# A change to a kernel

A Trainium2 kernel in raw Bass. Each change is traced through the code before it is run; then its result is given, and at the end why.

## The inputs

From the reference program:

~~~python
D_MODEL = 1024
BATCH = 1
SEQ = 256
DEPTH = 1
RET_HEADS = 8
RET_DK = 64
RET_DV = 128
RET_CHUNK = 128
ROPE_BASE = 10000.0
SB_HEADS = 8
SB_DH = 64
SB_BLOCK = 128
PEER_HEADS = 8
N_KEYS = 128
N_EXPERTS = N_KEYS * N_KEYS
PEER_TOPK = 16
PEER_DKEY = 256
PEER_CHUNK = 128
EPS = 1e-6
RET_QK = RET_HEADS * RET_DK
RET_V = RET_HEADS * RET_DV
SB_W = SB_HEADS * SB_DH
IN_SIZES = (RET_QK, RET_QK, RET_V, RET_V, SB_W, SB_W, SB_W, D_MODEL, D_MODEL)
IN_WIDTH = sum(IN_SIZES)
D_MIX = D_MODEL
ATTN_HEADS = 8
ATTN_HD = 64
ATTN_W = ATTN_HEADS * ATTN_HD
MOBA_BLOCK = 256
MOBA_TOPK = 3
Q_BLOCK = 128
REC_HEADS = 4
REC_DK = 128
REC_DV = 128
REC_W = REC_HEADS * REC_DK
REC_VW = REC_HEADS * REC_DV
REC_CHUNK = 64
PEER_NKEYS = 128
PEER_N = PEER_NKEYS * PEER_NKEYS
PEER_TOKEN_BLOCK = 128
NORM_EPS = 1e-6
IN_WIDTHS = [ATTN_W, ATTN_W, ATTN_W, REC_W, REC_W, REC_VW, REC_VW]
IN_COLS = sum(IN_WIDTHS)
IN_SPLITS = [int(c) for c in np.cumsum(IN_WIDTHS)[:-1]]
def setup_inputs(seed=0):
    out = dict(first_inputs(seed))
    for name, value in second_inputs(seed + 1).items():
        if name != "x":
            out[name + "_2"] = value
    return out
def setup_inputs(seed=0):
    import zlib
    import numpy as np
    out = dict(_drawn_inputs(seed))
    spreads = {}
    factors = {'ret_q_norm': 3.087,
     'ret_k_norm': 3.537,
     'ret_group_norm': 3.331,
     'sb_q_norm': 4.626,
     'sb_k_norm': 4.966,
     'rec_norm_g_2': 3.239,
     'norm2_g_2': 5.721}
    for name, (base, spread) in spreads.items():
        noise = np.random.default_rng([zlib.crc32(name.encode()), seed]).standard_normal(out[name].shape)
        drawn = base * np.exp(spread * noise) if base else spread * noise
        out[name] = __import__('jax').numpy.asarray(drawn.astype(out[name].dtype))
    for name, factor in factors.items():
        out[name] = (out[name] * factor).astype(out[name].dtype)
    return out
~~~

## The kernel

This version passes the check below. Parts that the changes do not touch are left out, as marked.

~~~python
from contextlib import ExitStack
import numpy as np
import concourse.bass as bass
from concourse import mybir
P = 128
F32 = mybir.dt.float32
F16 = mybir.dt.float16
F32R = mybir.dt.float32r
U32 = mybir.dt.uint32
ALU = mybir.AluOpType
ACT = mybir.ActivationFunctionType
AX = mybir.AxisListType
D = 1024
S = 256
TT = S // P
KC = D // P
EPS = 1e-6
HEADS = 8
HD = 64
RDV = 128
REC_H = 4
TOPK = 16
NKEY = 128
SLOT = 1024
SC = 256
KH = SLOT // SC
HALVES = KC // KH
RING = 4
# ... lines 29 to 34 left out
IN1_SLOTS, IN2_SLOTS = slots_of(IN1), slots_of(IN2)
# ... lines 36 to 49 left out
ORDER = [("in1", HALVES * len(IN1_SLOTS)), ("ret", HALVES * 4), ("sb", 4), ("out1", HALVES * 4), ("q1", Q_TILES),
         ("u1", E_TILES), ("v1", E_TILES), ("in2", HALVES * len(IN2_SLOTS)), ("out2", HALVES * 4), ("q2", Q_TILES),
         ("u2", E_TILES), ("v2", E_TILES)]
FIRST, N_SLOTS = {}, 0
for _name, _n in ORDER:
    FIRST[_name] = N_SLOTS
    N_SLOTS += _n
assert all(FIRST[_k] % RING == 0 for _k in ("q1", "u1", "v1", "in2", "q2", "u2", "v2")) and N_SLOTS % RING == 0
NORM_PARTS = (1, 4, 2, 4, 2)
NORM_GROUPS = (((0, 2),), ((0, 2),), ((0, 1), (1, 2)), ((0, 2),), ((0, 1), (1, 2)))
NORM_AT = [sum(len(g) for g in NORM_GROUPS[:k]) for k in range(5)]
# ... lines 61 to 67 stand in the diff
        steps.append(("proj", s))
        for i in range(4):
            if s == HEADNORM[i]:
                steps.append(("headnorm", i))
            if s == HEADNORM[i] + (4 if i < 2 else 3):
# ... lines 73 to 87 left out
    steps = []
# ... lines 89 to 117 left out
def block_program(nc, weights, const1, const2, gains, keys_in, x, out):
    with ExitStack() as ctx:
        def sb(name, shape, dt=F32):
            return ctx.enter_context(nc.sbuf_tensor(name, shape, dt))
        def over_at(name, base, at, shape, dt=F32):
            return nc.alloc_sbuf_tensor_at(name, shape, dt, offset=offset_of[base] + at)
        def sem(name):
            return ctx.enter_context(nc.semaphore(name))
        offset_of = {}
        def placed(name, shape, dt=F32):
            offset_of[name] = nc.sbuf_base
            return sb(name, shape, dt)
        ring = sb("ring", [P, RING, SLOT])
        whi = sb("whi", [P, RING, SLOT], F32R)
        wlo = sb("wlo", [P, RING, SLOT], F32R)
        act = placed("act", [P, NKEY, S])
        xres = sb("xres", [P, TT, D])
        hhi = sb("hhi", [P, KC, S], F32R)
        hlo = sb("hlo", [P, KC, S], F32R)
        ident = sb("ident", [P, P])
        iota = sb("iota", [P, NKEY], F16)
        iota16 = sb("iota16", [P, TOPK])
# ... lines 140 to 145 stand in the diff
        qT = work[:, 2048:3072].rearrange("p (b c t) -> p b c t", b=2, c=2)
        cand = work[:, 3072:3840].rearrange("p (b k) -> p b k", b=3)
        idx = work[:, 3840:4352].rearrange("p (t h c k) -> p t h c k", t=TT, h=HEADS, c=2).bitcast(U32)
        top = work[:, 4352:4608].rearrange("p (t h k) -> p t h k", t=TT, h=HEADS)
        pos = work[:, 4608:4864].rearrange("p (t h k) -> p t h k", t=TT, h=HEADS).bitcast(U32)
        scale = work[:, 5120:5376].rearrange("p (t c) -> p t c", t=TT)
# ... lines 152 to 174 left out
        raw1 = {}
        for n, _, w in IN1:
            raw1[n], at = carve(at, TT, w)
        tmpA, at = carve(at, TT, 512)
        tmpB_at = at
        tmpB, at = carve(at, TT, 512)
        headsT1 = {}
        headsT_at = at
        for n in ("rq", "rk", "sq", "sk"):
            headsT1[n], at = carve(at, HEADS // 2, S)
        c1, at = carve(at, const1.shape[1])
        retm, at = carve(at, 2, 384)
        rety, _ = carve(TT * D, TT, HEADS, RDV)
        sbt, at = carve(at, 2, 6, 384)
# ... lines 189 to 194 stand in the diff
        sblo = over_at("sblo", "act", 4 * headsT_at, [P, HEADS // 2, S], F32R)
        cc = 0
        def col(n, *shape):
# ... lines 198 to 202 left out
        rope = col(TT * 4 * HD).rearrange("p (t k c) -> p t k c", t=TT, k=4)
# ... lines 204 to 206 left out
        strict = col(384)
        hgain = col(4 * HD).rearrange("p (k c) -> p k c", k=4)
# ... lines 209 to 259 left out
        slot_in = [sem(f"slot_in{j}") for j in range(RING)]
        hi_ready = [sem(f"hi_ready{j}") for j in range(RING)]
        lo_ready = [sem(f"lo_ready{j}") for j in range(RING)]
        left_ready = sem("left_ready")
        sb_left = sem("sb_left_ready")
        slot_used = sem("slot_used")
        turn_in = sem("turn_in")
        const_in = sem("const_in")
# ... lines 268 to 271 left out
        dve_step = sem("dve_step")
        act_step = sem("act_step")
        nsq = sem("norm_sums_ready")
        n_hi = sem("norm_highs_ready")
        nvar = sem("norm_var_ready")
        nstd = sem("norm_std_ready")
        nrec = sem("norm_reciprocal_ready")
# ... lines 279 to 285 stand in the diff
        hTc = sem("head_transposed_copied")
        rs_ready = sem("ret_scores_ready")
# ... lines 288 to 292 left out
        rg_ready = sem("ret_gated_ready")
        rg_opened = sem("ret_gate_opened")
# ... lines 295 to 301 stand in the diff
        arg_ready = sem("sb_arg_ready")
        wexp_ready = sem("sb_exp_ready")
        w_ready = sem("sb_weights_ready")
# ... lines 305 to 345 left out
            return slice(u * w, (u + 1) * w)
        def bank(i, a=0, b=512):
# ... lines 348 to 353 stand in the diff
            def load(k, j):
                sp.dma_start(ring[:, j, :], weights[k * RING + j]).then_inc(slot_in[j], 16)
# ... lines 356 to 359 left out
            sp.dma_start(c1, const1).then_inc(const_in, 16)
            sp.dma_start(keys1[:, :, :], keys_in[0]).then_inc(const_in, 16)
            sp.dma_start(iota[:, :], gains["iota"]).then_inc(const_in, 16)
            sp.dma_start(iota16[:, :], gains["iota16"]).then_inc(const_in, 16)
# ... lines 364 to 368 left out
        def _(pool):
            def lows(first, end, places):
                with pool.Fori(first, end) as k:
                    for j in places:
                        pool.wait_ge(hi_ready[j], k + 1)
# ... lines 374 to 384 left out
        N_TURN, N_CONST = 16 * 2, 16 * 4
        def tiles(ap):
            return ap.rearrange("p t (h c) -> p (t h) c", c=HD)
        @block.tensor
        def _(pe):
# ... lines 390 to 419 left out
            def natural(lhs, i, u, wait, halves=HALVES, left=None):
                for half in range(halves):
# ... lines 422 to 425 left out
                    for t in range(TT):
                        for c in range(KH):
                            kc = half * KH + c
                            if left is not None and t == 0 and c % 2 == 0:
                                pe.wait_ge(left_ready, left + kc // 2 + 1)
# ... lines 431 to 434 left out
                    mm.then_inc(slot_used, 1)
            def columns(i, u, wait, left=None):
                for half in range(HALVES):
# ... lines 438 to 441 left out
                    for t in range(2):
                        for c in range(KH):
                            kc = half * KH + c
                            if left is not None and t == 0 and c % 2 == 0:
                                pe.wait_ge(left_ready, left + kc // 2 + 1)
# ... lines 447 to 449 left out
                    mm.then_inc(slot_used, 1)
# ... lines 451 to 453 left out
            def attention1():
                for what, i in schedule1():
                    if what == "proj":
                        natural(H, HALVES * i, i, proj_copied, left=LEFT["in1"] if i == 0 else None)
                    elif what == "headT":
                        name = ("rq", "rk", "sq", "sk")[i]
                        pe.wait_ge(hready, i + 1)
                        for r in range(2):
                            if i:
                                pe.wait_ge(hTc, 2 * i + r - 1)
# ... lines 464 to 469 left out
                    elif what == "ret_scores":
                        if i == 0:
                            pe.wait_ge(hTc, 4)
                        else:
                            pe.wait_ge(rm_ready, i)
                        q, kT = headsT1["rq"][rows(i), i // 2, :], headsT1["rk"][rows(i), i // 2, :]
                        pe.matmul(bank(3, 0, S), kT[:, 0:P], q, start=True, stop=True)
                        pe.matmul(bank(3, S, S + P), kT[:, P:S], q[:, P:S], start=True, stop=True).then_inc(rs_ready, 1)
                    elif what == "ret_values":
                        pe.wait_ge(rm_ready, i + 1)
                        if i == 0:
                            pe.wait_ge(proj_copied, 8)
                        else:
                            pe.wait_ge(rv_copied, i)
                        m, v = retm[:, i % 2, :], raw1["rv"][:, :, i * RDV:(i + 1) * RDV]
                        pe.matmul(bank(6, 0, P), m[:, 0:P], v[:, 0, :], start=True, stop=True)
                        pe.matmul(bank(6, P, 2 * P), m[:, P:S], v[:, 0, :], start=True, stop=False)
                        pe.matmul(bank(6, P, 2 * P), m[:, S:S + P], v[:, 1, :], start=False, stop=True)\
                          .then_inc(rv_ready, 1)
# ... lines 489 to 503 stand in the diff
                        pe.matmul(bank(1, S, S + P), tri, ls[:, S:S + P], start=True, stop=True,
                                  skip_group_check=True).then_inc(later_ready, 1)
                    elif what == "sb_values":
                        pe.wait_ge(w_ready, i + 1)
                        if i == 0:
                            pe.wait_ge(proj_copied, 14)
                        if i >= 2:
                            pe.wait_ge(so_copied, i - 1)
                        w, v = sbt[:, i % 2, 5, :], raw1["sv"][:, :, i * HD:(i + 1) * HD]
                        pe.matmul(ps[rows(i), 2, 0:S], v[:, 0, :], w[:, 0:S], start=True, stop=False,
                                  skip_group_check=True)
                        pe.matmul(ps[rows(i), 2, P:S], v[:, 1, :], w[:, S:S + P], start=False, stop=True,
# ... lines 516 to 519 left out
                pe.wait_ge(proj_copied, len(IN1_SLOTS))
# ... lines 521 to 529 left out
            def attention2():
                base = len(IN1_SLOTS)
                pe.wait_ge(const2_in, 16)
                for what, i in schedule2():
# ... lines 534 to 538 left out
                    elif what == "m_scores":
                        if i == 0:
                            pe.wait_ge(proj_copied, base + 8)
                        else:
                            pe.wait_ge(m_max, i)
                        q, kT = colT["qa"][rows(i), i // 2, :], colT["ka"][rows(i), i // 2, :]
                        pe.matmul(bank(0, 0, P), q[:, 0:P], kT[:, 0:P], start=True, stop=True)
                        pe.matmul(bank(0, P, P + S), q[:, P:S], kT, start=True, stop=True).then_inc(m_ready, 1)
# ... lines 547 to 554 left out
                    elif what == "m_values":
                        pe.wait_ge(m_Tc, i + 1)
                        if i == 0:
                            pe.wait_ge(proj_copied, base + 10)
# ... lines 559 to 583 left out
                    elif what == "rec_values":
                        pe.wait_ge(g_sx, 1)
                        pe.wait_ge(g_sc, TT * 8)
                        pe.wait_ge(proj_copied, base + 12)
# ... lines 588 to 605 left out
            def experts(b, keys):
                n = peer[b]
                first_q, first_u, first_v = FIRST[f"q{b + 1}"], FIRST[f"u{b + 1}"], FIRST[f"v{b + 1}"]
                def tile(j, dst, left=None):
                    for kc in range(KC):
                        if left is not None and kc % 2 == 0:
                            pe.wait_ge(left_ready, left + kc // 2 + 1)
# ... lines 613 to 615 left out
                    mm.then_inc(slot_used, 1)
                for h in range(HEADS + 1):
# ... lines 618 to 624 left out
                    if h:
# ... lines 626 to 629 left out
                        for t in range(TT):
                            for c in range(2):
                                kT = keys[:, c if b == 0 else 2 * g + c, :]
# ... lines 633 to 668 left out
                def v_round(k, first=False, last=False, gate_after=()):
                    for j in range(RING):
# ... lines 671 to 673 left out
                        for t in ((1, 0) if first and j == 0 else (0, 1)):
                            if first and j == 0 and t == 0:
                                pe.wait_ge(n["gelu_done"], E_TILES // 2)
                            for half in range(2):
                                c, a = slice(half * 512, (half + 1) * 512), slice(t * P, (t + 1) * P)
                                mm = split_product(bank(2 * t + half),
                                                   (shi[:, j // 2, j % 2, a], slo[:, j // 2, j % 2, a]),
                                                   (whi[:, j, c], wlo[:, j, c]), first and j == 0, last and j == RING - 1)
                                if last and j == RING - 1 and 2 * t + half < 3:
                                    mm.then_inc(n["acc_ready"], 1)
                        mm.then_inc(slot_used, 1)
# ... lines 685 to 689 left out
                v_round(HALF_ROUND - 1, gate_after=LAST_GATED)
                with pe.Fori(HALF_ROUND, ROUNDS - 1) as k:
                    v_round(k)
# ... lines 693 to 699 stand in the diff
            norm_turns(2)
            attention2()
            norm_turns(3)
# ... lines 703 to 705 left out
        def _(eng):
            steps = [0]
            def settle(ins):
                steps[0] += 1
                ins.then_inc(act_step, 1)
                eng.wait_ge(act_step, steps[0])
            def square(k, t, u):
                c, at = part(k, u), t * NORM_PARTS[k] + u
                eng.activation(xs[:, t, c], xres[:, t, c], ACT.Square, accum_out=stat[:, 0, at:at + 1]).then_inc(nsq, 1)
            def roots(k, g):
                a, b = NORM_GROUPS[k][g]
                eng.wait_ge(nvar, NORM_AT[k] + g + 1)
                eng.activation(stat[:, 2, a:b], stat[:, 1, a:b], ACT.Sqrt).then_inc(nstd, 1)
            def norm(k, end):
                for g, (a, b) in enumerate(NORM_GROUPS[k]):
                    roots(k, g)
                    eng.wait_ge(nrec, NORM_AT[k] + g + 1)
                    for t in range(a, b):
                        eng.activation(scale[:, t, :], ident[:, :], ACT.Copy, scale=stat[:, 3, t:t + 1]).then_inc(nscale, 1)
# ... lines 725 to 731 left out
            split = [0]
            def highs_to(end):
                for m in range(split[0], end):
                    eng.wait_ge(slot_in[m % RING], 16 * (m // RING + 1))
                    if m >= RING:
                        eng.wait_ge(slot_used, m - RING + 1)
                    eng.activation(whi[:, m % RING, :], ring[:, m % RING, :], ACT.Copy).then_inc(hi_ready[m % RING], 1)
                split[0] = end
# ... lines 740 to 744 left out
            def residual_squares(i):
                k, first = 2 * i + 1, FIRST[f"out{i + 1}"] + RING
                eng.preload_act_table(ACT.Sqrt)
                for u in range(4):
                    if u < 3:
                        highs_to(first + HALVES * (u + 1))
                    eng.wait_ge(o_used, 4 * i + u + 1)
                    square(k, 0, u)
            def rows(h):
                return slice(HD * (h % 2), HD * (h % 2) + HD)
            FUNC = {"qr": ACT.Silu, "gr": ACT.Silu, "fr": ACT.Sigmoid}
            def through(name, func, ready, done):
                eng.wait_ge(proj_copied, ready)
                eng.activation(raw1[name], raw1[name], func).then_inc(done, 1)
            def attention1():
# ... lines 760 to 773 stand in the diff
                            eng.wait_ge(hTr, 2 * i + r + 1)
                            eng.activation(headsT1[name][:, 2 * r:2 * r + 2, :],
                                           bank((7, 1)[r]).rearrange("p (j c) -> p j c", j=2), ACT.Copy).then_inc(hTc, 1)
                    elif what == "ret_values":
                        eng.wait_ge(rv_ready, i + 1)
                        eng.activation(rety[:, :, i, :], bank(6, 0, S).rearrange("p (t c) -> p t c", t=TT), ACT.Copy)\
                           .then_inc(rv_copied, 1)
                    elif what == "ret_norm" and i == 1:
                        through("rg", ACT.Silu, 18, rg_opened)
                    elif what == "ret_norm" and i == 2:
# ... lines 784 to 792 stand in the diff
                        b = sbt[:, i % 2, :, :]
                        eng.activation(b[:, 3, :], b[:, 2, :], ACT.Exp).then_inc(wexp_ready, 1)
                    elif what == "sb_values":
                        eng.wait_ge(so_ready, i + 1)
                        eng.activation(sbT[rows(i), i // 2, :], ps[rows(i), 2, 0:S], ACT.Copy).then_inc(so_copied, 1)
# ... lines 798 to 804 stand in the diff
            def attention2():
                base = len(IN1_SLOTS)
                eng.wait_ge(g_lbm, 1)
                eng.activation(lbs[:, 4:6, :], lbs[:, 2:4, :], ACT.Exp).then_inc(g_lbe, 1)
                for what, i in schedule2():
                    if what == "proj":
                        name, off = IN2_SLOTS[i]
                        u = base + i
                        eng.wait_ge(slot_used, FIRST["in2"] + HALVES * (i + 1))
                        dst = (colT[name][:, off // P:off // P + 2, :] if name in colT else raw2[name][:, :, off:off + SC])
                        eng.activation(dst, bank(4 + u % 2).rearrange("p (t c) -> p t c", t=2), FUNC.get(name, ACT.Copy))\
                           .then_inc(proj_copied, 1)
# ... lines 817 to 823 left out
                    elif what == "m_turn":
# ... lines 825 to 827 left out
                        eng.activation(mpT[:, i % 2, :], bank(1, 0, 384), ACT.Copy).then_inc(m_Tc, 1)
                    elif what == "m_values":
                        eng.wait_ge(m_out, i + 1)
                        eng.activation(catT[rows(i), i // 2, :], ps[rows(i), 2, 0:S], ACT.Copy).then_inc(m_outc, 1)
# ... lines 832 to 835 left out
                    elif what == "rec_decay" and i:
                        eng.wait_ge(g_dlt, i)
                        if i < 8:
                            v, h = level(dlt, i)
                            eng.activation(v[:, :, h:], v[:, :, h:], ACT.Exp)
                            eng.activation(v[:, :, 0:h], v[:, :, 0:h], ACT.Exp, scale=-1.0).then_inc(g_exp, 1)
                        else:
                            eng.activation(dlt[:, :, 0, :], dlt[:, :, 0, :], ACT.Exp, scale=-1.0)
                            eng.activation(dlt[:, :, 1, :], cum[:, :, 1, :], ACT.Exp).then_inc(g_exp, 1)
                    elif what == "rec_level" and i == 8:
                        eng.wait_ge(g_s, TT * 8 + 1)
                        eng.activation(Sx.rearrange("p h c -> p (h c)"), bank(6), ACT.Copy).then_inc(g_sx, 1)
# ... lines 848 to 852 left out
                    elif what == "rec_norm":
                        eng.wait_ge(g_var, 1)
                        eng.activation(stat[:, 7, 0:8], stat[:, 6, 0:8], ACT.Sqrt).then_inc(g_std, 1)
                for b in range(2):
                    eng.wait_ge(t_ready, 8 + b + 1)
                    eng.activation(hhi[:, 4 + 2 * b:6 + 2 * b, :], bank(6 + b).rearrange("p (j c) -> p j c", j=2),
                                   ACT.Copy).then_inc(t_copied, 1)
                highs_to(FIRST["out2"] + RING)
                residual_squares(1)
            def experts(b):
                n = peer[b]
                first_q, first_u, first_v = FIRST[f"q{b + 1}"], FIRST[f"u{b + 1}"], FIRST[f"v{b + 1}"]
                def high(m, j, k=0):
                    eng.wait_ge(slot_in[j], k * 16 + 16 * (m // RING + 1))
                    eng.wait_ge(slot_used, k * RING + (m - RING + 1))
                    eng.activation(whi[:, j, :], ring[:, j, :], ACT.Copy).then_inc(hi_ready[j], 1)
                for h in range(HEADS + 1):
                    if h < HEADS:
                        eng.wait_ge(slot_used, first_q + 2 * h + 2)
# ... lines 872 to 890 left out
                def left(p, j):
                    eng.activation(shi[:, j, :, :], act[:, bass.ds(p * 2, 2), :], ACT.Copy).then_inc(n["shi_ready"], 1)
# ... lines 893 to 897 left out
                eng.activation(esel[:, :, 2, :, :].rearrange("p t h k -> p t (h k)"),
                               esel[:, :, 2, :, :].rearrange("p t h k -> p t (h k)"), ACT.Exp).then_inc(n["exp_ready"], 1)
# ... lines 900 to 910 left out
                eng.wait_ge(slot_used, first_u + E_TILES)
# ... lines 912 to 936 left out
            eng.wait_ge(const_in, N_CONST)
# ... lines 938 to 962 left out
        def _(eng):
            steps = [0]
            def tick(ins):
                steps[0] += 1
                ins.then_inc(dve_step, 1)
            def settle(ins):
                tick(ins)
                eng.wait_ge(dve_step, steps[0])
# ... lines 971 to 974 left out
            def reciprocals(k, g):
                (a, b), n = NORM_GROUPS[k][g], NORM_PARTS[k]
                eng.wait_ge(nsq, SQUARES_AT[k] + (ACT_SQUARES[k] if b == TT else ACT_SQUARES[k] // 2))
                eng.wait_ge(dve_step, steps[0])
# ... lines 979 to 982 left out
                eng.tensor_scalar(stat[:, 1, a:b], sums, 1.0 / D, EPS, ALU.mult, ALU.add).then_inc(nvar, 1)
                eng.wait_ge(nstd, NORM_AT[k] + g + 1)
                eng.reciprocal(stat[:, 3, a:b], stat[:, 2, a:b]).then_inc(nrec, 1)
            def norm(k):
                for g in range(len(NORM_GROUPS[k])):
                    reciprocals(k, g)
                for c in range(KC):
                    eng.wait_ge(n_hi, KC * k + c // 2 * 2 + 2)
                    last = eng.scalar_tensor_tensor(hlo[:, c, :], bank(c // 2, (c % 2) * S, (c % 2 + 1) * S),
                                                    gcol[:, k, c:c + 1], hhi[:, c, :].bitcast(F32), ALU.mult, ALU.subtract)
                    if c % 2:
                        last.then_inc(left_ready, 1)
            def rest(b, src):
                c = slice(2 * b, 2 * b + 2)
                eng.tensor_tensor(hlo[:, c, :], src, hhi[:, c, :].bitcast(F32), ALU.subtract).then_inc(left_ready, 1)
# ... lines 998 to 1001 left out
                settle(eng.tensor_copy(hhi[:, c, :], src[:, c, :]))
                rest(b, src[:, c, :])
# ... lines 1004 to 1043 stand in the diff
                        if i >= 2:
                            eng.wait_ge(rv_ready, i - 1)
                        eng.tensor_tensor(retm[:, i % 2, :], bank(3, 0, 384), dmask[:, i, :], ALU.mult).then_inc(rm_ready, 1)
                    elif what == "ret_norm":
                        Y = rety.rearrange("p t h c -> p (t h) c")
                        A = xs.rearrange("p t (h c) -> p (t h) c", c=RDV)
                        if i == 0:
                            eng.wait_ge(rv_copied, HEADS)
                            settle(eng.tensor_reduce(stat[:, 4, :], Y, AX.X, ALU.add))
                            settle(eng.tensor_scalar(stat[:, 5, :], stat[:, 4, :], 1.0 / RDV, None, ALU.mult))
                            tick(eng.tensor_tensor(Y, Y, over(stat[:, 5, :], RDV), ALU.subtract))
                        elif i == 1:
                            eng.wait_ge(dve_step, steps[0])
                            settle(eng.tensor_tensor(A, Y, Y, ALU.mult))
                            settle(eng.tensor_reduce(stat[:, 4, :], A, AX.X, ALU.add))
                            eng.tensor_scalar(stat[:, 5, :], stat[:, 4, :], 1.0 / RDV, EPS, ALU.mult, ALU.add)\
                               .then_inc(rg_var, 1)
                        elif i == 2:
                            eng.wait_ge(rg_std, 1)
                            settle(eng.reciprocal(stat[:, 5, :], stat[:, 4, :]))
                            settle(eng.tensor_tensor(Y, Y, over(stat[:, 5, :], RDV), ALU.mult))
                            for t in range(TT):
                                tick(eng.tensor_tensor(rety[:, t], rety[:, t], ggain, ALU.mult))
                        else:
                            eng.wait_ge(dve_step, steps[0])
                            eng.wait_ge(rg_opened, 1)
                            eng.tensor_tensor(Y, Y, raw1["rg"].rearrange("p t (h c) -> p (t h) c", c=RDV), ALU.mult)\
# ... lines 1071 to 1097 stand in the diff
                eng.wait_ge(so_copied, HEADS)
                settle(eng.tensor_copy(sbhi[:, :, :], sbT))
                eng.tensor_tensor(sblo[:, :, :], sbT, sbhi[:, :, :].bitcast(F32), ALU.subtract).then_inc(sb_left, 1)
                eng.wait_ge(proj_copied, len(IN1_SLOTS))
                for u in range(8):
                    c = slice((u % 4) * SC, (u % 4 + 1) * SC)
                    y = bank(4 + u % 2).rearrange("p (t c) -> p t c", t=TT)
                    eng.wait_ge(ga_opened if u < 4 else gb_opened, 1)
                    if u < 4:
                        eng.wait_ge(slot_used, FIRST["ret"] + HALVES * (u + 1))
                        eng.tensor_tensor(mixed[:, :, c], y, raw1["ga"][:, :, c], ALU.mult).then_inc(ya_used, 1)
                    else:
                        eng.wait_ge(slot_used, FIRST["sb"] + u - 4 + 1)
                        eng.tensor_tensor(tmpA[:, :, 0:SC], y, raw1["gb"][:, :, c], ALU.mult).then_inc(ya_used, 1)
                        eng.wait_ge(ya_used, u + 1)
                        last = eng.tensor_tensor(mixed[:, :, c], mixed[:, :, c], tmpA[:, :, 0:SC], ALU.add)
                        if u < 7:
                            settle(last)
                last.then_inc(mix_ready, 1)
# ... lines 1117 to 1120 left out
            def residual(k):
                for u in range(4):
                    c = slice(u * SC, (u + 1) * SC)
                    eng.wait_ge(slot_used, FIRST[f"out{k + 1}"] + HALVES * (u + 1))
                    eng.tensor_tensor(xres[:, :, c], xres[:, :, c], bank(4 + u % 2).rearrange("p (t c) -> p t c", t=TT),
                                      ALU.add).then_inc(o_used, 1)
                    eng.wait_ge(o_used, 4 * k + u + 1)
                    square(2 * k + 1, u)
            def attention2():
# ... lines 1130 to 1133 left out
                eng.tensor_tensor(lbs[:, 3, :], lbl[:, 1, :], lbs[:, 0, :], ALU.subtract).then_inc(g_lbm, 1)
# ... lines 1135 to 1142 left out
                for what, i in schedule2():
                    if what == "m_scores":
# ... lines 1145 to 1150 left out
                        eng.tensor_reduce(mstat(i, 0, 1), l[:, P:P + S], AX.X, ALU.max, negate=True).then_inc(m_max, 1)
# ... lines 1152 to 1157 left out
                    elif what == "rec_prep":
                        f = colT["fr"]
                        eng.wait_ge(proj_copied, base + 4)
# ... lines 1161 to 1163 left out
                        eng.wait_ge(dve_step, steps[0])
                        eng.tensor_scalar(kk.rearrange("p h t c -> p (h t c)"), f.rearrange("p h c -> p (h c)"), -1.0, 1.0,
                                          ALU.mult, ALU.add).then_inc(g_f, 1)
# ... lines 1167 to 1170 left out
                        eng.wait_ge(dve_step, steps[0])
# ... lines 1172 to 1206 left out
                    elif what == "rec_squares":
                        Y = ry.rearrange("p t h c -> p (t h) c")
                        A = rt.rearrange("p t h c -> p (t h) c")
# ... lines 1210 to 1244 left out
            def experts(b):
                n = peer[b]
                first_v = FIRST[f"v{b + 1}"]
                for h in range(HEADS):
                    eng.wait_ge(n["s_copied"], h + 1)
                    for t in range(TT):
# ... lines 1251 to 1253 left out
                        last = eng.tensor_tensor(s.rearrange("p (a b) -> p a b", a=TOPK), over(val[:, 0, :], TOPK),
# ... lines 1255 to 1261 left out
                for t in range(TT):
# ... lines 1263 to 1265 left out
                    eng.wait_ge(dve_step, steps[0])
# ... lines 1267 to 1273 left out
                    last = eng.tensor_tensor(esel[:, t, 2, :, :], top[:, t, :, :],
# ... lines 1275 to 1277 left out
                last.then_inc(n["sums_ready"], 1)
# ... lines 1279 to 1282 left out
                eng.wait_ge(dve_step, steps[0])
                settle(eng.reciprocal(stat[:, 1, 0:16], stat[:, 0, 0:16]))
                settle(eng.tensor_scalar(stat[:, 1, 0:16], stat[:, 1, 0:16], GATE_SCALE, None, ALU.mult))
                for t in range(TT):
                    last = eng.tensor_tensor(g[:, t], g[:, t], over(stat[:, 1, t * HEADS:(t + 1) * HEADS], TOPK), ALU.mult)
                    if t == 0:
                        tick(last)
                last.then_inc(n["sel_ready"], 1)
                eng.wait_ge(n["selT_ready"], 1)
                settle(eng.tensor_copy(ghi, bank(5, 0, S)))
                eng.tensor_tensor(bank(5, S, 2 * S), bank(5, 0, S), ghi, ALU.subtract).then_inc(n["rows_ready"], 1)
                eng.wait_ge(n["rows_ready"], 1)
                def hot(k, c, base, half, j):
                    at = k * (2 * TOK) + c * TOK
                    eng.tensor_tensor(eq1[:, j], iota[:, half * HALF:(half + 1) * HALF].unsqueeze(1).to_broadcast([P, TOK, HALF]),
                                      over(row(0, at), HALF), ALU.is_equal).then_inc(n["eq_ready"], 1)
# ... lines 1299 to 1302 left out
                    eng.tensor_tensor(hot1[:, j, 1], eq1[:, j], over(row(3, at), HALF), ALU.mult).then_inc(n["hot_ready"], 1)
# ... lines 1304 to 1324 left out
                def low(k, j):
                    eng.wait_ge(hi_ready[j], k + (first_v // RING + 1))
# ... lines 1327 to 1347 left out
                for a in range(4):
                    if a < 3:
                        eng.wait_ge(n["acc_ready"], a + 1)
                    else:
                        eng.wait_ge(slot_used, first_v + E_TILES)
# ... lines 1353 to 1358 stand in the diff
            eng.wait_ge(const_in, N_CONST)
            attention1()
# ... lines 1361 to 1373 left out
def shape_constants():
# ... lines 1375 to 1381 left out
    sc = f(HD ** -0.5)
    rope = np.stack([cos, sin, cos * sc, sin * sc], 1).reshape(TT, P, 4 * HD).transpose(1, 0, 2).reshape(P, -1)
# ... lines 1384 to 1391 left out
    strict = np.concatenate([j < i, j + P < i1], 1).astype(f)
# ... lines 1393 to 1450 left out
~~~

## The check

Each version is built for the chip and then run in the instruction-level simulator with its race detector on. The run must end, and the outputs must be finite and agree with the reference within bounds. A version can fail by a data race, a semaphore race, a deadlock, NaN or inf, wrong values, a read of memory that it has not written, or a refusal by the build. The simulator fills memory that was never written with NaN and refuses most reads of bytes that still belong to an earlier tile. The race detector takes semaphore waits and drains, with what follows from them, as order. Queue order serves between TensorE's matmuls and transposes, except in the row-tile case below; on another engine it does not order a compute instruction's write after an earlier compute instruction's read, whatever the distance. It also counts as data races, when nothing orders them, two engines on one PSUM bank and 32-partition quadrant, reads included; two matmuls from different row tiles of one tiling mode into one bank and quadrant; and two Pool instructions in which different Q7 cores both read or both write the same 16 partitions, the cores being counted from each operand's start partition. A wait on an engine's compute instruction covers its earlier compute instructions. Most reads of SBUF or PSUM bytes last written under another tensor's name are refused, padding included.

## Change 1, to the kernel above

~~~diff
--- before.py
+++ after.py
@@ -61,7 +61,7 @@
 ACT_SQUARES = (1, 4, 4, 4, 4)
 SQUARES_AT = [sum(ACT_SQUARES[:k]) for k in range(5)]
 HEADNORM = (1, 3, 9, 11)
-DVE_SPLITS = range(15, len(IN1_SLOTS))
+DVE_SPLITS = range(14, len(IN1_SLOTS))
 def schedule1():
     steps = []
     for s in range(len(IN1_SLOTS)):
@@ -140,6 +140,7 @@
         gcol = sb("gcol", [P, 4, KC])
         val = sb("val", [P, 2, TOPK])
         stat = sb("stat", [P, 8, 16])
+        eps = sb("eps", [P, 8])
         work = placed("work", [P, 5632])
         ps = ctx.enter_context(nc.psum_tensor("ps", [P, 8, 512], F32))
         scores = work[:, 0:2048].rearrange("p (b t c k) -> p b t c k", b=4, t=TT, c=2)
@@ -189,6 +190,7 @@
         keys1, at = carve(at, 2, NKEY)
         assert at <= S * NKEY, at
         start = TT * D
+        squares1 = {n: v.rearrange("p a b -> p (a b)").rearrange("p (t c) -> p t c", t=TT) for n, v in headsT1.items()}
         sbT, _ = carve(start + 4 * TT * 512, HEADS // 2, S)
         mixed, _ = carve(start + 2 * TT * 512, TT, D)
         sbhi = over_at("sbhi", "act", 4 * tmpB_at, [P, HEADS // 2, S], F32R)
@@ -279,7 +281,9 @@
         nscale = sem("norm_scale_ready")
         nT = sem("norm_turned")
         proj_copied = sem("proj_copied")
-        hvar = sem("head_var_ready")
+        hsq = sem("head_squares_ready")
+        hsum = sem("head_sums_ready")
+        tables_in = sem("tables_in_psum")
         hstd = sem("head_std_ready")
         hready = sem("head_ready")
         hTr = sem("head_transposed")
@@ -295,7 +299,6 @@
         ga_opened = sem("branch_gate_a_opened")
         gb_opened = sem("branch_gate_b_opened")
         z_ready = sem("sb_scores_ready")
-        neg_ready = sem("sb_negabs_ready")
         ln_ready = sem("sb_log_ready")
         stay_ready = sem("sb_stay_ready")
         later_ready = sem("sb_later_ready")
@@ -348,6 +351,12 @@
             return ps[:, i, a:b]
         def row(w, at):
             return ps[:, 4 + w // 2, bass.ds((w % 2) * S + at, TOK)]
+        rope_gain = bank(0).rearrange("p (i t k c) -> p i t k c", i=2, t=TT, k=2)
+        head_gain = bank(2, 0, 2 * HD).rearrange("p (i c) -> p i c", i=2)
+        head_scale = bank(2, 2 * HD, 2 * HD + 16)
+        turned_sin = [bank(i).rearrange("p (h c) -> p h c", c=HD) for i in (3, 6)]
+        strict_ps = bank(7, 0, 384)
+        Z_BANK = (0, 3)
         LEFT = {n: 4 * i for i, n in enumerate(("in1", "ret", "mix", "q1", "in2", "cat", "q2"))}
         @block.sync
         def _(sp):
@@ -489,15 +498,18 @@
                     elif what == "sb_scores":
                         if i == 0:
                             pe.wait_ge(hTc, 8)
-                        else:
-                            pe.wait_ge(neg_ready, i)
+                        elif i >= 2:
+                            pe.wait_ge(stay_ready, i - 1)
                         q, kT = headsT1["sq"][rows(i), i // 2, :], headsT1["sk"][rows(i), i // 2, :]
-                        pe.matmul(bank(0, 0, S), kT[:, 0:P], q, start=True, stop=True)
-                        pe.matmul(bank(0, S, S + P), kT[:, P:S], q[:, P:S], start=True, stop=True).then_inc(z_ready, 1)
+                        z = Z_BANK[i % 2]
+                        pe.matmul(bank(z, 0, S), kT[:, 0:P], q, start=True, stop=True)
+                        pe.matmul(bank(z, S, S + P), kT[:, P:S], q[:, P:S], start=True, stop=True).then_inc(z_ready, 1)
                     elif what == "sb_later":
                         pe.wait_ge(stay_ready, i + 1)
                         if i:
                             pe.wait_ge(arg_ready, i)
+                        else:
+                            pe.wait_ge(const_in, N_CONST)
                         ls = sbt[:, i % 2, 0, :]
                         pe.matmul(bank(1, 0, S), tri, ls[:, 0:S], start=True, stop=False, skip_group_check=True)
                         pe.matmul(bank(1, P, S), ones, ls[:, S:S + P], start=False, stop=True, skip_group_check=True)
@@ -693,7 +705,6 @@
                 v_round(ROUNDS - 1, last=True)
             pe.wait_ge(turn_in, N_TURN)
             norm_turns(0)
-            pe.wait_ge(const_in, N_CONST)
             attention1()
             norm_turns(1)
             experts(0, keys1)
@@ -760,14 +771,19 @@
                 for what, i in schedule1():
                     if what == "proj":
                         name, off = IN1_SLOTS[i]
+                        out = bank(4 + i % 2).rearrange("p (t c) -> p t c", t=TT)
+                        highs_to(HALVES * i + 1 + RING)
                         eng.wait_ge(slot_used, HALVES * (i + 1))
-                        eng.activation(raw1[name][:, :, off:off + SC], bank(4 + i % 2).rearrange("p (t c) -> p t c", t=TT),
-                                       ACT.Copy).then_inc(proj_copied, 1)
+                        if name in squares1:
+                            eng.activation(squares1[name][:, :, off:off + SC], out, ACT.Square).then_inc(hsq, 1)
+                        eng.activation(raw1[name][:, :, off:off + SC], out, ACT.Copy).then_inc(proj_copied, 1)
                         if i not in DVE_SPLITS:
                             highs_to(HALVES * (i + 1) + RING)
+                        else:
+                            split[0] = HALVES * (i + 1) + RING
                     elif what == "headnorm":
-                        eng.wait_ge(hvar, i + 1)
-                        eng.activation(stat[:, 7, :], stat[:, 6, :], ACT.Sqrt).then_inc(hstd, 1)
+                        eng.wait_ge(hsum, i + 1)
+                        eng.activation(stat[:, 7, :], stat[:, 5, :], ACT.Sqrt, bias=eps[:, 0:1], scale=1.0 / HD).then_inc(hstd, 1)
                     elif what == "headT":
                         name = ("rq", "rk", "sq", "sk")[i]
                         for r in range(2):
@@ -784,9 +800,12 @@
                         eng.wait_ge(rg_var, 1)
                         eng.activation(stat[:, 4, :], stat[:, 5, :], ACT.Sqrt).then_inc(rg_std, 1)
                     elif what == "sb_scores":
-                        eng.wait_ge(neg_ready, i + 1)
+                        eng.wait_ge(z_ready, i + 1)
+                        if i >= 2:
+                            eng.wait_ge(w_ready, i - 1)
                         b = sbt[:, i % 2, :, :]
-                        settle(eng.activation(b[:, 3, :], b[:, 2, :], ACT.Exp))
+                        settle(eng.activation(b[:, 2, :], bank(Z_BANK[i % 2], 0, 384), ACT.Abs))
+                        settle(eng.activation(b[:, 3, :], b[:, 2, :], ACT.Exp, scale=-1.0))
                         eng.activation(b[:, 4, :], b[:, 3, :], ACT.Ln, bias=1.0).then_inc(ln_ready, 1)
                     elif what == "sb_later":
                         eng.wait_ge(arg_ready, i + 1)
@@ -798,7 +817,6 @@
                 turned(0)
                 through("ga", ACT.Sigmoid, 22, ga_opened)
                 through("gb", ACT.Sigmoid, 26, gb_opened)
-                split[0] = FIRST["ret"] + RING
                 highs_to(FIRST["out1"] + RING)
                 turned(1)
                 residual_squares(0)
@@ -1004,40 +1022,44 @@
             def over(ap, n):
                 return ap.unsqueeze(2).to_broadcast([P, ap.shape[1], n])
             def attention1():
-                split = DVE_SPLITS[0] * HALVES + RING
+                eng.wait_ge(left_ready, LEFT["in1"] + 4)
+                for k in range(2):
+                    tick(eng.tensor_tensor(rope_gain[:, k], rope[:, :, 2 * k:2 * k + 2, :],
+                                           hgain[:, k:k + 1, :].unsqueeze(2).to_broadcast([P, TT, 2, HD]), ALU.mult))
+                tick(eng.tensor_scalar(head_gain[:, 0], hgain[:, 2, :], HD ** -0.5, None, ALU.mult))
+                tick(eng.tensor_copy(head_gain[:, 1], hgain[:, 3, :]))
                 for what, i in schedule1():
                     if what == "proj" and i in DVE_SPLITS:
-                        for m in range(split, split + HALVES):
-                            eng.wait_ge(slot_in[m % RING], 16 * (m // RING + 1))
-                            eng.wait_ge(slot_used, m - RING + 1)
-                            eng.tensor_copy(whi[:, m % RING, :], ring[:, m % RING, :]).then_inc(hi_ready[m % RING], 1)
-                        split += HALVES
+                        m = HALVES * i + 1 + RING
+                        eng.wait_ge(slot_in[m % RING], 16 * (m // RING + 1))
+                        eng.wait_ge(slot_used, m - RING + 1)
+                        eng.tensor_copy(whi[:, m % RING, :], ring[:, m % RING, :]).then_inc(hi_ready[m % RING], 1)
                     elif what == "headnorm":
                         name = ("rq", "rk", "sq", "sk")[i]
                         X = tiles(raw1[name])
-                        A, B = tiles(tmpA), tiles(tmpB)
-                        eng.wait_ge(proj_copied, HEADNORM[i] + 1)
+                        eng.wait_ge(hsq, 2 * i + 2)
                         if i:
                             eng.wait_ge(hready, i)
-                        settle(eng.tensor_tensor(A, X, X, ALU.mult))
-                        settle(eng.tensor_reduce(stat[:, 5, :], A, AX.X, ALU.add))
-                        eng.tensor_scalar(stat[:, 6, :], stat[:, 5, :], 1.0 / HD, EPS, ALU.mult, ALU.add).then_inc(hvar, 1)
+                        eng.tensor_reduce(stat[:, 5, :], tiles(squares1[name]), AX.X, ALU.add).then_inc(hsum, 1)
                         eng.wait_ge(hstd, i + 1)
-                        settle(eng.reciprocal(stat[:, 5, :], stat[:, 7, :]))
-                        settle(eng.tensor_tensor(X, X, over(stat[:, 5, :], HD), ALU.mult))
-                        g = hgain[:, i:i + 1, :].to_broadcast([P, 16, HD])
-                        last = eng.tensor_tensor(X, X, g, ALU.mult)
+                        settle(eng.reciprocal(head_scale, stat[:, 7, :]))
+                        eng.wait_ge(proj_copied, HEADNORM[i] + 1)
+                        settle(eng.tensor_tensor(X, X, over(head_scale, HD), ALU.mult))
                         if i < 2:
-                            settle(last)
-                            X4, A4, B4 = (v.rearrange("p (t h) c -> p t h c", t=TT) for v in (X, A, B))
+                            X4, A4 = (v.rearrange("p (t h) c -> p t h c", t=TT) for v in (X, tiles(tmpA)))
+                            cs, sn = (rope_gain[:, i, :, k:k + 1, :].to_broadcast([P, TT, HEADS, HD]) for k in range(2))
                             for t in range(TT):
-                                cs = rope[:, t, 2 * i:2 * i + 1, :].to_broadcast([P, HEADS, HD])
-                                sn = rope[:, t, 2 * i + 1:2 * i + 2, :].to_broadcast([P, HEADS, HD])
-                                tick(eng.tensor_tensor(A4[:, t], X4[:, t], cs, ALU.mult))
-                                settle(eng.tensor_tensor(B4[:, t], X4[:, t], sn, ALU.mult))
+                                tick(eng.tensor_tensor(turned_sin[t], X4[:, t], sn[:, t], ALU.mult))
+                            settle(eng.tensor_tensor(A4, X4, cs, ALU.mult))
                             H2 = HD // 2
-                            tick(eng.tensor_tensor(X[:, :, 0:H2], A[:, :, 0:H2], B[:, :, H2:HD], ALU.subtract))
-                            last = eng.tensor_tensor(X[:, :, H2:HD], B[:, :, 0:H2], A[:, :, H2:HD], ALU.add)
+                            for t in range(TT):
+                                x, a, s = X4[:, t], A4[:, t], turned_sin[t]
+                                tick(eng.tensor_tensor(x[:, :, 0:H2], a[:, :, 0:H2], s[:, :, H2:HD], ALU.subtract))
+                                last = eng.tensor_tensor(x[:, :, H2:HD], a[:, :, H2:HD], s[:, :, 0:H2], ALU.add)
+                                if t == 0:
+                                    tick(last)
+                        else:
+                            last = eng.tensor_tensor(X, X, head_gain[:, i - 2:i - 1, :].to_broadcast([P, 16, HD]), ALU.mult)
                         last.then_inc(hready, 1)
                     elif what == "ret_scores":
                         eng.wait_ge(rs_ready, i + 1)
@@ -1071,27 +1093,24 @@
                                .then_inc(rg_ready, 1)
                     elif what == "sb_scores":
                         b = sbt[:, i % 2, :, :]
-                        z = bank(0, 0, 384)
-                        sc = HD ** -0.5
-                        eng.wait_ge(z_ready, i + 1)
-                        if i >= 2:
-                            eng.wait_ge(w_ready, i - 1)
-                        tick(eng.tensor_scalar(b[:, 0, :], z, -sc, 0.0, ALU.mult, ALU.min))
-                        settle(eng.tensor_scalar(b[:, 1, :], z, sc, 0.0, ALU.mult, ALU.min))
-                        eng.tensor_tensor(b[:, 2, :], b[:, 0, :], b[:, 1, :], ALU.add).then_inc(neg_ready, 1)
+                        z = bank(Z_BANK[i % 2], 0, 384)
+                        if i == 0:
+                            eng.wait_ge(hTc, 8)
+                            tick(eng.tensor_copy(strict_ps, strict))
                         eng.wait_ge(ln_ready, i + 1)
                         eng.wait_ge(dve_step, steps[0])
-                        tick(eng.tensor_tensor(b[:, 1, :], b[:, 1, :], b[:, 4, :], ALU.subtract))
-                        settle(eng.tensor_tensor(b[:, 0, :], b[:, 0, :], b[:, 4, :], ALU.subtract))
-                        eng.tensor_tensor(b[:, 0, :], b[:, 0, :], strict, ALU.mult).then_inc(stay_ready, 1)
+                        settle(eng.scalar_tensor_tensor(b[:, 0, :], z, 0.0, b[:, 4, :], ALU.max, ALU.add))
+                        tick(eng.scalar_tensor_tensor(b[:, 1, :], z, 0.0, b[:, 4, :], ALU.min, ALU.subtract))
+                        eng.tensor_tensor(b[:, 0, :], b[:, 0, :], strict_ps, ALU.mult).then_inc(stay_ready, 1)
                     elif what == "sb_later":
                         b = sbt[:, i % 2, :, :]
                         eng.wait_ge(later_ready, i + 1)
-                        eng.tensor_tensor(b[:, 2, :], b[:, 1, :], bank(1, 0, 384), ALU.add).then_inc(arg_ready, 1)
+                        eng.wait_ge(dve_step, steps[0])
+                        eng.tensor_tensor(b[:, 2, :], b[:, 1, :], bank(1, 0, 384), ALU.subtract).then_inc(arg_ready, 1)
                         if i >= 2:
                             eng.wait_ge(so_ready, i - 1)
                         eng.wait_ge(wexp_ready, i + 1)
-                        eng.tensor_tensor(b[:, 5, :], b[:, 3, :], strict, ALU.mult).then_inc(w_ready, 1)
+                        eng.tensor_tensor(b[:, 5, :], b[:, 3, :], strict_ps, ALU.mult).then_inc(w_ready, 1)
                 for b in range(4):
                     eng.wait_ge(t_copied, b + 1)
                     rest(b, turned(b))
@@ -1353,6 +1372,7 @@
                     c = slice((a % 2) * 512, (a % 2 + 1) * 512)
                     eng.scalar_tensor_tensor(xres[:, a // 2, c], bank(a), 1.0 / GATE_SCALE, xres[:, a // 2, c], ALU.mult, ALU.add)\
                        .then_inc(n["done"], 1)
+            tick(eng.memset(eps[:, :], EPS))
             eng.wait_ge(x_in, 16 * TT)
             square(0, 0)
             norm(0)
~~~

### Trace

1. Hunks in order.
- `DVE_SPLITS` starts at 14.
- `eps` [P, 8] joins SBUF before `work`.
- `squares1` is a [P, TT, 512] view of `headsT1`.
- Semaphores: `hvar` and `neg_ready` go; `hsq`, `hsum` and an unused `tables_in` come.
- PSUM tables: `rope_gain` bank 0, `head_gain` and `head_scale` bank 2, `turned_sin` banks 3 and 6, `strict_ps` bank 7, `Z_BANK` (0, 3).
- TensorE: sb_scores alternates banks; `const_in` wait moves to sb_later 0.
- ScalarE: early `highs_to`, Square, Sqrt with bias, Abs and Exp with scale -1, a `split[0]` line removed.
- VectorE: tables built, one split per slot, headnorm and stick-breaking rewritten, `eps` memset.

2. Space, in bytes per partition. ring, whi and wlo: 49152. act: 131072. xres, hhi and hlo: 24576. ident 512, iota 256, iota16 64, gcol 128, val 128, stat 512, work 22528. The sum is 228928. With 32 for `eps` it is 228960, against 229376 for 224 KiB. The passing code already exceeds the 208 KiB figure, so the full 16 KiB of descriptor scratch is evidently not carved out here. That is 416 bytes below 224 KiB, before any reserve; `work` stays 32-byte aligned. Allocations in omitted lines cannot be added.

3. `eps`: who writes it before ScalarE's `bias=eps[:, 0:1]`? VectorE's memset comes before `square(0, 0)`; ScalarE waits `hsum`, raised by a later VectorE instruction, which covers it. sqrt(sum/64 + EPS) equals the old formula.

4. Weight highs, HALVES = 2. At slot i ScalarE converts m = 2i+4 after slot_used 2i+1. The odd one, m = 2i+5, goes to ScalarE for i < 14 and to VectorE otherwise, after slot_used m-3 = 2i+2.
- i = 13: split ends at 32.
- i = 14: `highs_to(33)` does 32, VectorE does 33, split becomes 34.
- i = 25: 54 and 55, split 56, which is FIRST["ret"] + RING, the value of the removed line.

Can `hi_ready[1]` be raised by both engines unordered? m = 29 is ScalarE's, m = 33 VectorE's. VectorE waits slot_used 30, so TensorE has consumed slot 29 after its high was ready. The return to ScalarE at m = 57 waits slot_used 54, covering 53. TensorE's slot i needs conversions from step i-2 only, earlier in the shared schedule: no cycle there.

5. Table build. VectorE waits `left_ready` 4, its own norm's last increment, so its reads of banks 0 to 3 are complete; `n_hi` waits had ordered ScalarE's reads. `const_in` is waited on before `attention1()`, so rope and hgain are present. `rope_gain` fills 2·2·2·64 = 512 words; `head_gain` plus `head_scale` take 144 words of bank 2. All writes are fp32. The ticks are covered by headnorm 0's settles.

6. Squares. ScalarE reads bank 4+i%2 twice, and the Copy's `proj_copied` covers the Square before TensorE refills. The waits fit slots 0-1, 2-3, 8-9, 10-11: `hsq` 2, 4, 6, 8, as HEADNORM implies. The squares sit where the transposed heads go later. Could headT's copy overwrite them while VectorE reduces? That copy follows `hTr`, which follows `hready`, raised after the reduce. Closed.

7. Headnorm arithmetic. `rope_gain[i,t,k,c]` is rope[t,2i+k,c]·gain; the halves combine as before. For sq, `HD ** -0.5` is folded into the gain; sk keeps its own. Every VectorE instruction has at most one PSUM input: X with sn, X with cs, a with s, X with `head_scale`, X with `head_gain`. That respects the Trainium skill's PSUM page, by which a second PSUM input would read as zeros.

8. Headnorm hazards. Both sine products are ticked, then `settle(... A4 ...)` waits for all of them, so the in-place writes of x come after the reads. Headnorm 1 rewrites `turned_sin` and tmpA after `wait_ge(hready, 1)`, whose increment is headnorm 0's last instruction. stat row 5 is rewritten only after `hstd`, and row 7 only after `hsum`, which follows the settled reciprocal.

9. PSUM handover. Banks 3 and 6 next go to ret_scores 0, which waits hTc 4, after hready 2, and to ret_values, which is later. Bank 0 goes to sb_scores 0 after hTc 8. Bank 2 goes to sb_values after all four headnorms. `strict_ps` overwrites bank 7 after VectorE waits hTc 8, so ScalarE's last head copies have finished.

10. Bank 3 for odd stick-breaking heads. sb_scores 1 has no wait of its own. Can VectorE still be masking a ret_scores result there? `ret_values` 7 on TensorE waits `rm_ready` 8, closing it if that step precedes sb_scores 1. The relevant schedule lines are left out. What shows is that sb_scores cannot precede headT 3 at slot 14, while retention scores can start after headT 1 at slot 7; eight retention heads plausibly end first. This remains open.

11. Stick-breaking values. Now b0 = max(z,0)+ln(1+exp(-|z|)), the negative of the old; b1 = min(z,0)-ln, as before. sb_later subtracts bank 1 instead of adding. The signs agree, and z already carries the scale.

12. Stick-breaking ordering, i = 2. ScalarE waits w_ready 1 before writing b2, b3, b4; that covers VectorE's b3 and b4 reads, and through `wexp_ready` ScalarE's own exp. VectorE rewrites b1 after ln_ready 3, which follows w_ready 1, which follows the argument's read. TensorE's old b0 read precedes later_ready 1. TensorE rewrites bank 0 after stay_ready 1, which follows both z reads and, through ln_ready, Abs. The first stt is settled before the strict multiply, and `wait_ge(dve_step, ...)` covers b1 in sb_later. The waits point to earlier steps: no deadlock.

13. The moved `const_in`: before sb_later, TensorE's printed attention1 operands are projections, heads and masks. tri and ones appear first in sb_later, behind the wait, and `experts(0, keys1)` comes after it. headT's lines 464-469 are left out; the identity is covered by the `turn_in` wait before norm_turns.

14. Bank 7 at the end: TensorE's sb_values 7 waits w_ready 8, the last read of `strict_ps`. ScalarE's and VectorE's `turned` work comes after the loop, so the matching transposes should come after that wait too; their lines are omitted.

15. Weighing. No printed line yields a failure. The riskiest new access is sb_scores 1 into bank 3, closed by `pe.wait_ge(rm_ready, i + 1)` at ret_values 7, given retention's heads end first. The thin SBUF margin is the second risk. The forecast is a pass, with a PSUM data race as the chief alternative.

Verdict before the run: it passes the check (chance of passing: 81 in 100).

### Result

The version passed the check. It also gave the right result on a Trainium2 chip.

## Why change 1 passed

A near version failed with a data race:

~~~text
RaceCondition: Single-core race (core 0)
WRITE(ps) without proper synchronization with prior op READ(ps) which is DVE instruction #5, but this WRITE is only synchronized with DVE instructions through #4.
Prior Instruction I-8203 : DVE TensorScalarPtr wait:S[norm_highs_ready]>=2 out=[dt.float32r@hlo_set:[[2048, 128], [1, 256]]] in=[dt.float32@ps_set:[[4096, 128], [1, 256]], dt.float32@gcol_set:[[32, 128], [1, 1]], dt.float32@hhi_set:[[2048, 128], [1, 256]]] op0=AluOpType.mult reverse0=False op1=AluOpType.subtract reverse1=False apply_transpose=False is_tensor_scalar_addr=False is_scalar_tensor_tensor=True is_tensor_tensor_scan=False negate_second_output=False 
[cut]
~~~

From that version to this one:

~~~diff
--- before.py
+++ after.py
@@ -355,5 +355,5 @@
         head_gain = bank(2, 0, 2 * HD).rearrange("p (i c) -> p i c", i=2)
         head_scale = bank(2, 2 * HD, 2 * HD + 16)
-        turned_sin = ps[:, 3:7:3, :].rearrange("p t (h c) -> p t h c", c=HD)
+        turned_sin = [bank(i).rearrange("p (h c) -> p h c", c=HD) for i in (3, 6)]
         strict_ps = bank(7, 0, 384)
         Z_BANK = (0, 3)
@@ -1023,4 +1023,5 @@
                 return ap.unsqueeze(2).to_broadcast([P, ap.shape[1], n])
             def attention1():
+                eng.wait_ge(left_ready, LEFT["in1"] + 4)
                 for k in range(2):
                     tick(eng.tensor_tensor(rope_gain[:, k], rope[:, :, 2 * k:2 * k + 2, :],
@@ -1048,9 +1049,14 @@
                             X4, A4 = (v.rearrange("p (t h) c -> p t h c", t=TT) for v in (X, tiles(tmpA)))
                             cs, sn = (rope_gain[:, i, :, k:k + 1, :].to_broadcast([P, TT, HEADS, HD]) for k in range(2))
-                            tick(eng.tensor_tensor(turned_sin, X4, sn, ALU.mult))
+                            for t in range(TT):
+                                tick(eng.tensor_tensor(turned_sin[t], X4[:, t], sn[:, t], ALU.mult))
                             settle(eng.tensor_tensor(A4, X4, cs, ALU.mult))
                             H2 = HD // 2
-                            tick(eng.tensor_tensor(X4[:, :, :, 0:H2], A4[:, :, :, 0:H2], turned_sin[:, :, :, H2:HD], ALU.subtract))
-                            last = eng.tensor_tensor(X4[:, :, :, H2:HD], A4[:, :, :, H2:HD], turned_sin[:, :, :, 0:H2], ALU.add)
+                            for t in range(TT):
+                                x, a, s = X4[:, t], A4[:, t], turned_sin[t]
+                                tick(eng.tensor_tensor(x[:, :, 0:H2], a[:, :, 0:H2], s[:, :, H2:HD], ALU.subtract))
+                                last = eng.tensor_tensor(x[:, :, H2:HD], a[:, :, H2:HD], s[:, :, 0:H2], ALU.add)
+                                if t == 0:
+                                    tick(last)
                         else:
                             last = eng.tensor_tensor(X, X, head_gain[:, i - 2:i - 1, :].to_broadcast([P, 16, HD]), ALU.mult)
~~~

The easiest place to break is the first table write. The norm's `scalar_tensor_tensor` instructions read banks 0 to 3 on VectorE, and `rope_gain` then fills bank 0 from the same engine. By the check's rule, queue order on VectorE does not order a write after an earlier read, whatever the distance.

The new `eng.wait_ge(left_ready, LEFT["in1"] + 4)` supplies the order. LEFT["in1"] is 0, and the norm raises `left_ready` on each odd `c`, four times, so the value 4 marks its last instruction and covers all eight reads.

The near version lacked that wait. Its message names a TensorScalarPtr waiting on norm_highs_ready>=2, reading 256 words of ps and writing hlo, as DVE #5, and says the write is synchronized only through #4. The printed part of the message does not name the writer. Likely it is the first `rope_gain` write: 2·2·64 = 256 words at the start of bank 0, exactly what `c` = 0 reads.

The split of `turned_sin` into two banks' lists also differs between the versions, but this message does not concern it; no run of that edit alone is shown.

Other new reuses are closed by printed waits: `hready` for `turned_sin`, `hTc` 8 for `strict_ps`, `stay_ready` for the alternating score banks from head 2 on. The first use of bank 3 by sb_scores 1 has no wait of its own and rests on the order of the left-out schedule lines.

The trace in hindsight. Step 5 decided the case: it names `left_ready` 4 as the norm's last increment and concludes that the reads of banks 0 to 3 are complete, which is the order the near version lacked. Step 15 ranked bank 3 at sb_scores 1 as riskier, and that was not where the near version broke.

The recount agrees: 228960 bytes by the printed tensors, 416 below 224 KiB before any reserve, splits 32, 34 and 56, and `hsq` 2, 4, 6, 8.

Step 10 rested on left-out schedule lines and a plausible order; the pass shows no race there. Steps 13 and 14 also leaned on omitted lines, and step 2 could not count omitted allocations; the build and the check accepted all three.

To carry over. When a Vector engine change places new tables in PSUM banks that the same engine read shortly before, look for a semaphore wait that covers the last of those reads, since queue order does not serve the check for a write after a read there.
